# A change to a kernel

A Trainium2 kernel in Tile for eight cores. Each change is traced through the code before it is run; then its result is given, and at the end why.

## The inputs

From the reference program:

~~~python
D_MODEL = 2048
BATCH = 1
SEQ = 256
DEPTH = 1
D_MIX = D_MODEL
A_HEADS = 4
A_HEAD_DIM = 128
A_VDIM = 2 * A_HEAD_DIM
A_WIDTH = A_HEADS * A_VDIM
Q_BLOCK = 128
M_HEADS = 4
M_QK_DIM = 128
M_VDIM = 256
M_WIDTH = M_HEADS * M_VDIM
M_CHUNK = 128
CONV_K = 4
GATE_CAP = 15.0
D_FF = 256 * ((8 * D_MODEL // 3 + 255) // 256)
EPS = 1e-6
SPLIT_SIZES = [
    A_HEADS * 2 * A_HEAD_DIM,
    A_HEADS * 2 * A_HEAD_DIM,
    A_WIDTH,
    M_HEADS * M_QK_DIM,
    M_HEADS * M_QK_DIM,
    M_WIDTH,
    M_WIDTH,
    M_HEADS,
    M_HEADS,
]
N_IN = sum(SPLIT_SIZES)
kernel_name = 'hymba_style_diffattn_mlstm_macaron'
_drawn_inputs = setup_float32
def setup_float32(seed: int = 0) -> dict:
    key = jax.random.key(0)
    ks = jax.random.split(key, 24)
    f32 = jnp.float32
    def nrm(k, shape, scale):
        return jax.random.normal(k, shape, f32) * scale
    def gain(k, shape):
        return 1.0 + 0.02 * jax.random.normal(k, shape, f32)
    f_bias = jnp.linspace(3.0, 6.0, M_HEADS, dtype=f32)[None, :] + nrm(ks[13], (DEPTH, M_HEADS), 0.1)
    return {
        'x': nrm(ks[0], (BATCH, SEQ, D_MODEL), 1.0),
        'ffn1_norm': gain(ks[1], (DEPTH, D_MODEL)),
        'ffn1_w_gate': nrm(ks[2], (DEPTH, D_MODEL, D_FF), D_MODEL ** -0.5),
        'ffn1_w_up': nrm(ks[3], (DEPTH, D_MODEL, D_FF), D_MODEL ** -0.5),
        'ffn1_w_down': nrm(ks[4], (DEPTH, D_FF, D_MODEL), D_FF ** -0.5),
        'mix_norm': gain(ks[5], (DEPTH, D_MODEL)),
        'w_in': nrm(ks[6], (DEPTH, D_MODEL, N_IN), D_MODEL ** -0.5),
        'lam_q1': nrm(ks[7], (DEPTH, A_HEAD_DIM), 0.1),
        'lam_k1': nrm(ks[8], (DEPTH, A_HEAD_DIM), 0.1),
        'lam_q2': nrm(ks[9], (DEPTH, A_HEAD_DIM), 0.1),
        'lam_k2': nrm(ks[10], (DEPTH, A_HEAD_DIM), 0.1),
        'attn_head_norm': gain(ks[11], (DEPTH, A_HEADS, A_VDIM)),
        'conv_w': nrm(ks[12], (DEPTH, CONV_K, 1, 2 * M_HEADS * M_QK_DIM), CONV_K ** -0.5),
        'conv_b': nrm(ks[14], (DEPTH, 2 * M_HEADS * M_QK_DIM), 0.01),
        'b_igate': nrm(ks[15], (DEPTH, M_HEADS), 0.1),
        'b_fgate': f_bias,
        'mlstm_head_norm': gain(ks[16], (DEPTH, M_HEADS, M_VDIM)),
        'w_out': nrm(ks[17], (DEPTH, D_MIX, D_MODEL), D_MIX ** -0.5),
        'ffn2_norm': gain(ks[18], (DEPTH, D_MODEL)),
        'ffn2_w_gate': nrm(ks[19], (DEPTH, D_MODEL, D_FF), D_MODEL ** -0.5),
        'ffn2_w_up': nrm(ks[20], (DEPTH, D_MODEL, D_FF), D_MODEL ** -0.5),
        'ffn2_w_down': nrm(ks[21], (DEPTH, D_FF, D_MODEL), D_FF ** -0.5),
        'final_norm': gain(ks[22], (D_MODEL,)),
    }
def setup_float32(seed=0):
    import zlib
    import numpy as np
    out = dict(_drawn_inputs(seed))
    spreads = {}
    factors = {'ffn1_norm': 5.133,
     'mix_norm': 2.869,
     'lam_k1': 3.802,
     'lam_q2': 3.709,
     'attn_head_norm': 142.518,
     'conv_b': 64.0,
     'b_igate': 200.0,
     'mlstm_head_norm': 188.994,
     'ffn2_norm': 28.343,
     'final_norm': 22.564}
    for name, (base, spread) in spreads.items():
        noise = np.random.default_rng([zlib.crc32(name.encode()), seed]).standard_normal(out[name].shape)
        drawn = base * np.exp(spread * noise) if base else spread * noise
        out[name] = __import__('jax').numpy.asarray(drawn.astype(out[name].dtype))
    for name, factor in factors.items():
        out[name] = (out[name] * factor).astype(out[name].dtype)
    return out
def setup_inputs():
    return {k: jnp.asarray(v).astype(jnp.bfloat16) for k, v in setup_float32(0).items()}
~~~

## The kernel

This version passes the check below. Parts that the changes do not touch are left out, as marked.

~~~python
import numpy as np
import concourse.bass as bass
from concourse import mybir
BF = mybir.dt.bfloat16
F32 = mybir.dt.float32
F16 = mybir.dt.float16
AF = mybir.ActivationFunctionType
OP = mybir.AluOpType
AX = mybir.AxisListType
ALL8 = ("core_a", "core_b", "hbm")
HEAD = ("core_b", "hbm")
def input_shard_spec():
# ... lines 13 to 26 left out
def kernel(tc, ins, outs):
    nc = tc.nc
    PE, V, S, P = nc.tensor, nc.vector, nc.scalar, nc.gpsimd
    out = outs[0]
    EPS = 1e-6
    D = 2048
    NEG = -1.0e30
    SC = 128.0 ** -0.5
    LAM_INIT = 0.2
    HSC = 1.0 / 16
    XSC = 1.0 / 16
    SYNC_DEP = mybir.DependencyInfo(mybir.DependencyClass.Sync, mybir.DependencyReason.DATA)
    table = np.zeros((8, 128, 12), np.float32)
# ... lines 40 to 45 left out
    with (
        tc.sbuf_pool(name="one", bufs=1) as one,
        tc.sbuf_pool(name="wrk", bufs=2) as wrk,
        tc.psum_pool(name="acc", bufs=4) as accp,
        tc.psum_pool(name="mx", bufs=4) as mxp,
    ):
        def acc(shape, dt=F32):
# ... lines 53 to 58 stand in the diff
            if len(stream) >= depth:
# ... lines 60 to 79 stand in the diff
            for a in range(2):
                nc.sync.dma_start(
                    out=xin[a][:, cq * 1024:(cq + 1) * 1024],
                    in_=xsrc[:, a, cq * 1024:(cq + 1) * 1024])
        xload(0)
# ... lines 85 to 99 left out
        WA1, WB1 = gu_tiles()
# ... lines 101 to 110 left out
        flags = one.tile([128, 12], F32, name="flags")
# ... lines 112 to 117 left out
        wload(wd1[0:64, 5, :], wd1s[640:704, :])
        wi = ins["w_in"][0].rearrange("(k p) c -> p k c", p=128)
        WT = one.tile([128, 16, 512], BF, name="WT")
        WV = one.tile([128, 16, 264], BF, name="WV")
        off0 = nc.s_assert_within(hh * 128 * (2 - tt) + tt * 3072, 0, 3456)
# ... lines 123 to 135 stand in the diff
        maskT = one.tile([128, 128], F32, name="maskT")
        maskN = one.tile([128, 128], BF, name="maskN")
        def sel(t, init, op, fill, cm, st):
            P.memset(t[:], init)
# ... lines 140 to 146 left out
        onesf = one.tile([128, 128], F32, name="onesf")
# ... lines 148 to 150 left out
        negbig = one.tile([128, 128], F32, name="negbig")
        V.memset(negbig[:], NEG)
        epst = one.tile([128, 1], F32, name="epst")
        V.memset(epst[:], EPS)
        epsx = one.tile([128, 1], F32, name="epsx")
# ... lines 156 to 175 left out
        RB = [one.tile([128, 8, 256], F16, name="RB%d" % a) for a in range(2)]
        XS = [[one.tile([128, 256], BF if s else F16, name="XS%d%d" % (s, a)) for a in range(2)] for s in range(2)]
        XG0 = [one.tile([128, 8, 256], F16, name="XG0%d" % a) for a in range(2)]
        XF = [one.tile([128, 8, 258], BF, name="XF%d" % a) for a in range(2)]
        XG = [[t[:] for t in XG0], [t[:, :, 0:256] for t in XF]]
        SS = [[one.tile([1, 128], F32, name="SS%d%d" % (s, a)) for a in range(2)] for s in range(2)]
        SG = [[one.tile([8, 128], F32, name="SG%d%d" % (s, a)) for a in range(2)] for s in range(2)]
        YS = [one.tile([128, 256], BF, name="YS%d" % a) for a in range(2)]
        YG = [t[:].bitcast(BF) for t in RB]
        HS = [[one.tile([128, 256], BF, name="HS%d%d" % (a, g)) for g in range(2)]
# ... lines 186 to 191 left out
        shared = [t[:] for t in (*RB, *XG0, *XF, *SG[0], *SG[1])] + [HG[a][g] for a in range(2) for g in (2, 3)]
        with tc.collective(replica_groups=[list(range(8))], shared_outs=shared, sems=24) as cc:
            sem_iter = iter(cc.sems)
            def gather(dst, src, pat="R p f -> S p R f", whole=None, kind="repeat"):
# ... lines 196 to 205 stand in the diff
            V.tensor_copy(g1[:], pA[:])
            xT = one.tile([128, 16, 256], F16, name="xT", tag="xT")
            def transposes(kg):
                pt = mx([128, 2, 256], BF)
                for kk in range(2):
                    for a in range(2):
                        k = kg * 2 + kk
                        PE.transpose(pt[:, kk, a * 128:(a + 1) * 128], xin[a][:, k * 128:(k + 1) * 128], identb[:])
# ... lines 214 to 237 stand in the diff
                    PE.matmul(pr[:], lhsT=onesf[:], rhs=dg[:], start=True, stop=True)
                    V.tensor_copy(Rb1[:, a * 128:(a + 1) * 128], pr[:])
            def silu_mul(hdst, pg, pu, R, shape, tagx, sc=1.0):
# ... lines 241 to 251 stand in the diff
                for i in range(2):
# ... lines 253 to 259 stand in the diff
                    for j in range(2):
# ... lines 261 to 301 stand in the diff
                for j in range(5):
                    yield wload(wd2[:, j * 8:(j + 1) * 8, :], wd2s[j * 128:(j + 1) * 128, :, :])
                wd2h = wd2s[640:704].rearrange("q (i b) c -> q b i c", b=2)
                yield wload(wd2[0:64, 40:44, :], wd2h[:, 0])
                yield wload(wd2[64:128, 40:44, :], wd2h[:, 1])
            loads2 = load_2()
            def release(n, inst):
                for i in range(n):
                    d = next(loads2, None)
                    if d is not None and i == 0:
                        tc.add_manual_dep(d.ins, inst.ins.name, SYNC_DEP, reason="after exchange")
# ... lines 313 to 334 left out
            nlam = one.tile([128, 1], F32, name="nlam")
# ... lines 336 to 343 left out
            yA = one.tile([128, 2], F32, name="yA")
            V.tensor_scalar(out=yA[:], in0=pb[:, 4:6], scalar1=flags[:, 0:1], scalar2=1.0 - LAM_INIT, op0=OP.mult, op1=OP.mult)
            yB = one.tile([128, 2], F32, name="yB")
# ... lines 347 to 351 left out
            def down1(a, q0):
                ta = slice(a * 128, (a + 1) * 128)
# ... lines 354 to 371 left out
            def send_x(s, a, psrc, scale, gcol):
                ta = slice(a * 128, (a + 1) * 128)
                V.scalar_tensor_tensor(out=XR[:, :, ta], in0=psrc, scalar=scale, in1=XR[:, :, ta], op0=OP.mult, op1=OP.add)
                V.tensor_tensor(out=XS[s][a][:].rearrange("p (i t) -> p i t", i=2), in0=XR[:, :, ta],
                                in1=pb[:, gcol:gcol + 2].unsqueeze(2).to_broadcast([128, 2, 128]), op=OP.mult)
# ... lines 377 to 388 stand in the diff
                if nat:
                    PE.matmul(pr[:, 128:129], lhsT=SG[s][a][:], rhs=onesf[0:8, 0:1], start=True, stop=True)
# ... lines 391 to 420 stand in the diff
            for a in range(2):
                V.memset(Vt[a][:, 256:257], 1.0)
            CN = one.tile([128, 257], BF, name="CN")
# ... lines 424 to 467 stand in the diff
                V.tensor_scalar(out=th[:], in0=e2[:], scalar1=-30.0, scalar2=15.0, op0=OP.mult, op1=OP.add)
# ... lines 469 to 479 stand in the diff
                cm = sc1(a, "cm", 2)
                V.tensor_copy(cm[:], pcm[:])
                u = sc1(a, "u")
# ... lines 483 to 489 stand in the diff
                        PE.matmul(pc[:, c, :], lhsT=dgw[:, c * 4 + j, :], rhs=T4[:, c, a * 128 + j:a * 128 + j + 128], start=(j == 0), stop=(j == 3))
# ... lines 491 to 497 stand in the diff
                        diag = kb == a
                        o = pS[:, c, kb * 128:(kb + 1) * 128]
# ... lines 500 to 664 stand in the diff
                    pt = acc([128, 2, 2, 128])
                    for j in range(2):
                        for i in range(2):
                            for k in range(16):
                                PE.matmul(pt[:, i, j, :], lhsT=W[:, k, i, j * 128:(j + 1) * 128], rhs=xk(k), start=(k == 0), stop=(k == 15))
                    silu_mul(HS[a][g][:].rearrange("p (j t) -> p j t", j=2), pt[:, 0], pt[:, 1], R2, [128, 2, 128], "")
                    gather(HG[a][g], HS[a][g][:])
                pt = acc([128, 2, 128])
# ... lines 673 to 681 stand in the diff
                    PE.transpose(pxn[:, i, :], XR[:, i, a * 128:(a + 1) * 128], identf[:])
                xn = one.tile([128, 256], F32, name="xn%d" % a)
                S.copy(xn[:], pxn[:].rearrange("p i t -> p (i t)"))
                pd = acc([128, 256])
# ... lines 686 to 698 left out
                S.activation(jf[:], x3[:], AF.Square, accum_out=sq3[:])
                V.tensor_copy(FS[a][:, 256:257], sq3[:])
                V.tensor_tensor(out=FS[a][:, 257:258], in0=sq3[:], in1=FS[a][:, 256:257], op=OP.subtract)
                gather(FG[a][:], FS[a][:])
# ... lines 703 to 718 stand in the diff
~~~

## The check

Each version is built for the chip and then run in the instruction-level simulator with its race detector on. The run must end, and the outputs must be finite and agree with the reference within bounds. A version can fail by a data race, a semaphore race, a deadlock, NaN or inf, wrong values, a read of memory that it has not written, or a refusal by the build. The simulator fills memory that was never written with NaN and refuses most reads of bytes that still belong to an earlier tile. Tile gives a tile its slot at its first write; tiles of one tag take their slots in the order in which the code first writes them, while other ready work may be reordered; a deadlock over slots is found when the kernel is built.

## Change 1, to the kernel above

~~~diff
--- before.py
+++ after.py
@@ -53,6 +53,9 @@
             return accp.tile(shape, dt, name="acc", tag="acc")
         def mx(shape, dt=F32):
             return mxp.tile(shape, dt, name="mx", tag="mx")
+        ET = mybir.EngineType
+        region = tc.manual_schedule(engines={ET.PE, ET.DVE, ET.Activation, ET.SP, ET.Pool})
+        region.__enter__()
         stream = []
         def wload(dst, src, depth=3):
             d = nc.sync.dma_start(out=dst, in_=src)
@@ -60,20 +63,12 @@
                 tc.add_manual_dep(d.ins, stream[-depth].ins.name, SYNC_DEP, reason="pace")
             stream.append(d)
             return d
-        ORDER = mybir.DependencyInfo(mybir.DependencyClass.NoSync, mybir.DependencyReason.DATA)
-        def table(n, after=None):
-            t = S.add_instruction(mybir.InstLoadActFuncSet(name=nc.get_next_instruction_name(), act_func_set_id=n, ins=[], outs=[]))
-            t = getattr(t, "ins", t)
-            if after is not None:
-                tc.add_manual_dep(t, after.ins.name, ORDER, reason="table")
-            return t
-        def behind(i, t):
-            tc.add_manual_dep(i.ins, t.name, ORDER, reason="table")
-            return i
+        def table(n):
+            S.add_instruction(mybir.InstLoadActFuncSet(name=nc.get_next_instruction_name(), act_func_set_id=n, ins=[], outs=[]))
         LNEXP, SILU = 6, 18
         stgA = one.tile([16, 128], BF, name="stgA")
         nc.scalar.dma_start(out=stgA[:], in_=ins["ffn1_norm"][0].rearrange("(k i) -> k i", i=128))
-        t0 = table(LNEXP)
+        table(LNEXP)
         xin = [one.tile([128, D], BF, name="xin%d" % a, tag="xa%d" % a) for a in range(2)]
         xsrc = ins["x"][0].rearrange("(a p) c -> p a c", p=128)
         def xload(cq):
@@ -123,13 +118,14 @@
         off1 = nc.s_assert_within(hh * 128 * (2 - tt) + tt * 3456 + 128, 0, 3968)
         off2 = hh * 256 + tt * 4096 + 1024
         off4 = hh * 256 + tt * 2048 + 2048
-        wload(WT[:, :, 0:128], wi[:, :, bass.ds(off0, 128)])
-        wload(WT[:, :, 128:256], wi[:, :, bass.ds(off1, 128)])
-        for k in range(0, 16, 8):
-            wload(WT[:, k:k + 8, 256:512], wi[:, k:k + 8, bass.ds(off2, 256)])
         for k in range(0, 16, 8):
             wload(WV[:, k:k + 8, 0:256], wi[:, k:k + 8, bass.ds(off4, 256)])
         wload(WV[:, :, 256:264], wi[:, :, 6144:6152])
+        for k in range(0, 16, 8):
+            wload(WT[:, k:k + 8, 0:128], wi[:, k:k + 8, bass.ds(off0, 128)])
+            wload(WT[:, k:k + 8, 128:256], wi[:, k:k + 8, bass.ds(off1, 128)])
+        for k in range(0, 16, 8):
+            wload(WT[:, k:k + 8, 256:512], wi[:, k:k + 8, bass.ds(off2, 256)])
         identb = one.tile([128, 128], BF, name="identb")
         identf = one.tile([128, 128], F32, name="identf")
         tri = one.tile([128, 128], F32, name="tri")
@@ -196,10 +192,12 @@
                 s = next(sem_iter)
                 n = cc.remote_dma_broadcast_einops(dst, src, remote_sem=s, **{kind: pat})
                 cc.wait_inc(s, n, acquire=[whole if whole is not None else dst])
-            MS = tc.manual_schedule
-            ET = mybir.EngineType
-            start_region = MS(engines={ET.PE, ET.DVE, ET.Activation})
-            start_region.__enter__()
+            def warm(n, w=512, rhs=None):
+                for _ in range(n):
+                    pw = mx([128, w])
+                    PE.matmul(pw[:], lhsT=identb[:], rhs=rhs if rhs is not None else wo[:, 0:2, :].rearrange("p k c -> p (k c)"),
+                              start=True, stop=True)
+            warm(16, 128, identb[:])
             pA = mx([128, 16], BF)
             PE.transpose(pA[:, :], stgA[:], identb[0:16, 0:16])
             g1 = one.tile([128, 16], F32, name="g1")
@@ -214,24 +212,24 @@
                 V.tensor_tensor(out=xT[:, kg * 2, :], in0=pt[:, 0, :], in1=g1[:, kg * 2:kg * 2 + 1].to_broadcast([128, 256]), op=OP.mult)
                 S.activation(xT[:, kg * 2 + 1, :], pt[:, 1, :], AF.Identity, scale=g1[:, kg * 2 + 1:kg * 2 + 2])
             Rb1 = one.tile([128, 256], F32, name="Rb1")
+            ss4 = one.tile([128, 2, 2], F32, name="ss4")
+            def square(q, a):
+                junk = wrk.tile([128, 1024], BF, name="junk", tag="E1", bufs=1)
+                S.activation(junk[:], xin[a][:, q * 1024:(q + 1) * 1024], AF.Square, accum_out=ss4[:, a, q:q + 1])
             def x_stats():
-                ss4 = one.tile([128, 2, 2], F32, name="ss4")
-                for q in range(2):
-                    for a in range(2):
-                        junk = wrk.tile([128, 1024], BF, name="junk", tag="E1", bufs=1)
-                        S.activation(junk[:], xin[a][:, q * 1024:(q + 1) * 1024], AF.Square, accum_out=ss4[:, a, q:q + 1])
                 ssx = one.tile([128, 2], F32, name="ssx")
                 V.tensor_tensor(out=ssx[:], in0=ss4[:, :, 0], in1=ss4[:, :, 1], op=OP.add)
                 lnx = one.tile([128, 2], F32, name="lnx")
-                behind(S.activation(lnx[:], ssx[:], AF.Ln, scale=1.0 / D, bias=epst[:]), t0)
+                S.activation(lnx[:], ssx[:], AF.Ln, scale=1.0 / D, bias=epst[:])
                 rx = one.tile([128, 2], F32, name="rx")
-                rxi = S.activation(rx[:], lnx[:], AF.Exp, scale=-0.5)
+                S.activation(rx[:], lnx[:], AF.Exp, scale=-0.5)
+                table(SILU)
                 dgs = []
                 for a in range(2):
                     dg = wrk.tile([128, 128], F32, name="dg", tag="dg")
                     V.tensor_scalar(out=dg[:], in0=identf[:], scalar1=rx[:, a:a + 1], scalar2=None, op0=OP.mult)
                     dgs.append(dg)
-                return table(SILU, rxi), dgs
+                return dgs
             def x_rows(dgs):
                 for a, dg in enumerate(dgs):
                     pr = mx([128, 128])
@@ -241,11 +239,10 @@
                 gp = wrk.tile(shape, F32, name="gp", tag="gp" + tagx)
                 V.tensor_tensor(out=gp[:], in0=pg, in1=R, op=OP.mult)
                 e = wrk.tile(shape, F32, name="e", tag="e" + tagx)
-                act = S.activation(e[:], gp[:], AF.Silu)
+                S.activation(e[:], gp[:], AF.Silu)
                 gu = wrk.tile(shape, F32, name="gu", tag="gp" + tagx)
                 V.scalar_tensor_tensor(out=gu[:], in0=pu, scalar=sc, in1=R, op0=OP.mult, op1=OP.mult)
                 V.tensor_tensor(out=hdst, in0=gu[:], in1=e[:], op=OP.mult)
-                return act
             hT = one.tile([128, 6, 256], F16, name="hT")
             V.memset(hT[64:128, 5, :], 0.0)
             def gu_mm(pt, W, c0, k, xk, f0=0, n=256):
@@ -253,7 +250,7 @@
                     PE.matmul(pt[:, i, f0:f0 + n], lhsT=W[:, k, i, c0:c0 + 128], rhs=xk,
                               start=(k == 0 and i == 0), stop=(k == 15), skip_group_check=True)
             def ffn1_evac(j, pt):
-                return silu_mul(hT[:, j, :], pt[:, 0, :], pt[:, 1, :], Rb1[:], [128, 256], "", HSC)
+                silu_mul(hT[:, j, :], pt[:, 0, :], pt[:, 1, :], Rb1[:], [128, 256], "", HSC)
             pts = [acc([128, 2, 256]) for _ in range(2)]
             def first_tiles(k0, k1):
                 for k in range(k0, k1):
@@ -261,41 +258,53 @@
                         gu_mm(pts[j], WA1, j * 128, k, xT[:, k, :])
             for kg in range(4):
                 transposes(kg)
+            square(0, 0)
             first_tiles(0, 4)
+            square(0, 1)
             for kg in range(4, 8):
                 transposes(kg)
                 first_tiles(2 * kg - 4, 2 * kg - 2)
-            t1, dgs = x_stats()
+            square(1, 0)
+            square(1, 1)
+            dgs = x_stats()
             first_tiles(12, 16)
+            p5 = acc([128, 256])
+            p2 = acc([128, 2, 256])
+            def half_tile(k0, k1):
+                for k in range(k0, k1):
+                    for i in range(2):
+                        PE.matmul(p5[i * 64:(i + 1) * 64, :], lhsT=WB1[:, k, i, 384:448], rhs=xT[:, k, :],
+                                  start=(k == 0), stop=(k == 15), skip_group_check=True)
+            def tile_b(j, pt, k0, k1):
+                for k in range(k0, k1):
+                    gu_mm(pt, WB1, (j - 2) * 128, k, xT[:, k, :])
+            half_tile(0, 4)
+            tile_b(2, p2, 0, 4)
             x_rows(dgs)
-            start_region.__exit__(None, None, None)
-            pe_region = MS(engines={ET.PE})
-            pe_region.__enter__()
-            behind(ffn1_evac(0, pts[0]), t1)
+            ffn1_evac(0, pts[0])
             ffn1_evac(1, pts[1])
-            p5 = acc([128, 256])
-            for k in range(16):
-                for i in range(2):
-                    PE.matmul(p5[i * 64:(i + 1) * 64, :], lhsT=WB1[:, k, i, 384:448], rhs=xT[:, k, :],
-                              start=(k == 0), stop=(k == 15), skip_group_check=True)
+            half_tile(4, 8)
+            tile_b(2, p2, 4, 8)
+            p3 = acc([128, 2, 256])
+            tile_b(3, p3, 0, 8)
+            p4 = acc([128, 2, 256])
+            tile_b(4, p4, 0, 8)
+            half_tile(8, 12)
+            for j, pt in ((2, p2), (3, p3), (4, p4)):
+                tile_b(j, pt, 8, 12)
+            half_tile(12, 16)
             silu_mul(hT[0:64, 5, :], p5[0:64, :], p5[64:128, :], Rb1[0:64, :], [64, 256], "h", HSC)
-            p2 = acc([128, 2, 256])
-            for k in range(16):
-                gu_mm(p2, WB1, 0, k, xT[:, k, :])
-            ffn1_evac(2, p2)
-            for j in (3, 4):
-                p34 = acc([128, 2, 256])
-                for k in range(16):
-                    gu_mm(p34, WB1, (j - 2) * 128, k, xT[:, k, :])
-                last = ffn1_evac(j, p34)
-            t2 = table(LNEXP, last)
+            for j, pt in ((2, p2), (3, p3), (4, p4)):
+                tile_b(j, pt, 12, 16)
+                ffn1_evac(j, pt)
+            table(LNEXP)
             wo = one.tile([128, 16, 256], BF, name="wo", tag="xT")
             wos = ins["w_out"][0].rearrange("(k p) c -> p k c", p=128)
-            for k in range(0, 16, 8):
-                wload(wo[:, k:k + 8, :], wos[:, k:k + 8, :])
             WA2, WB2 = gu_tiles()
             wd2 = one.tile([128, 44, 256], BF, name="wd2", tag="wd")
             def load_2():
+                for k in range(0, 16, 8):
+                    yield wload(wo[:, k:k + 8, :], wos[:, k:k + 8, :])
                 yield from load_a(WA2, gate2, up2, 0, 16, 8)
                 yield from load_b(WB2, gate2, up2)
                 wd2s = ins["ffn2_w_down"][0].rearrange("(r q) c -> q r c", r=8)
@@ -377,12 +386,14 @@
                 gather(XG[s][a], XS[s][a][:])
                 sq = wrk.tile([128, 2, 128], BF, name="sq", tag="sq")
                 S.activation(sq[:], XR[:, :, ta], AF.Square)
+                return sq
+            def send_stats(s, a, sq):
                 ps = mx([1, 128])
                 for i in range(2):
                     PE.matmul(ps[:], lhsT=onesb[:], rhs=sq[:, i, :], start=(i == 0), stop=(i == 1))
                 S.copy(SS[s][a][:], ps[:])
                 gather(SG[s][a][:], SS[s][a][:], "R o t -> S (R o) t")
-            def recv_stats(s, a, nat, first=None):
+            def recv_stats(s, a, nat):
                 pr = mx([128, 129])
                 PE.matmul(pr[:, 0:128], lhsT=onesf[0:8, :], rhs=SG[s][a][:], start=True, stop=True)
                 n = 128
@@ -391,30 +402,26 @@
                     n = 129
                 ln = wrk.tile([128, 129], F32, name="lnr", tag="lnr")
                 q = XSC * XSC if s == 0 else 1.0
-                li = S.activation(ln[:, 0:n], pr[:, 0:n], AF.Ln, scale=q / D, bias=epsx[:] if s == 0 else epst[:])
-                if first is not None:
-                    behind(li, first)
+                S.activation(ln[:, 0:n], pr[:, 0:n], AF.Ln, scale=q / D, bias=epsx[:] if s == 0 else epst[:])
                 Rb = one.tile([128, 129], F32, name="Rb%d%d" % (s, a))
-                return Rb, S.activation(Rb[:, 0:n], ln[:, 0:n], AF.Exp, scale=-0.5)
-            def warm(n):
-                for _ in range(n):
-                    pw = mx([128, 512])
-                    PE.matmul(pw[:], lhsT=identb[:], rhs=wo[:, 0:2, :].rearrange("p k c -> p (k c)"), start=True, stop=True)
+                S.activation(Rb[:, 0:n], ln[:, 0:n], AF.Exp, scale=-0.5)
+                return Rb
             def sum1(a):
                 pS = acc([128, 2, 128])
                 for r in range(8):
                     PE.matmul(pS[:].rearrange("p i t -> p (i t)"), lhsT=identb[:], rhs=RB[a][:, r, :], start=(r == 0), stop=(r == 7))
-                send_x(0, a, pS[:], 0.5 / HSC, 0)
+                return send_x(0, a, pS[:], 0.5 / HSC, 0)
             for a, q0 in ((0, 0), (0, 2), (1, 0)):
                 for _ in down1(a, q0):
                     pass
             dn = down1(1, 2)
             next(dn)
             next(dn)
-            sum1(0)
+            sq0 = sum1(0)
             for _ in dn:
                 pass
-            warm(10)
+            send_stats(0, 0, sq0)
+            warm(6)
             T4 = one.tile([128, 4, 259], F16, name="T4")
             V.memset(T4[:, :, 0:3], 0.0)
             Vt = [one.tile([128, 257], F16, name="Vt%d" % a) for a in range(2)]
@@ -424,44 +431,28 @@
             m1 = one.tile([128, 1], F32, name="m1")
             Yg = [None, None]
             gates = [None, None]
-            def w_in(a):
-                xg = XG[0][a]
-                def xk(k):
-                    return xg[:, k // 2, (k % 2) * 128:(k % 2 + 1) * 128]
-                pV = acc([128, 264])
+            def sc1(a, nm, w=1):
+                return one.tile([128, w], F32, name="%s_%d" % (nm, a))
+            G = [{}, {}]
+            def xk(a, k):
+                return XG[0][a][:, k // 2, (k % 2) * 128:(k % 2 + 1) * 128]
+            def pv(a):
+                G[a]["pV"] = pV = acc([128, 264])
                 for k in range(16):
-                    mm = PE.matmul(pV[:], lhsT=xk(k), rhs=WV[:, k, :], start=(k == 0), stop=(k == 15))
+                    mm = PE.matmul(pV[:], lhsT=xk(a, k), rhs=WV[:, k, :], start=(k == 0), stop=(k == 15))
                     if k == 0:
-                        release(4 if a == 0 else 99, mm)
-                    if k % 8 == 7:
-                        yield
-                Rb, _ = recv_stats(0, a, True, t2 if a == 0 else None)
+                        release(6 if a == 0 else 99, mm)
+            def gate(a):
+                Rb = recv_stats(0, a, True)
+                pV = G[a]["pV"]
                 g8 = wrk.tile([128, 8], F32, name="g8", tag="g8")
                 V.scalar_tensor_tensor(out=g8[:], in0=pV[:, 256:264], scalar=Rb[:, 128:129], in1=bc[:, 2:10], op0=OP.mult, op1=OP.add)
                 V.tensor_tensor(out=g8[:], in0=g8[:], in1=flags[:, 4:12], op=OP.mult)
-                g2 = one.tile([128, 2], F32, name="g2_%d" % a)
-                V.reduce_sum(g2[:], g8[:].rearrange("p (i h) -> p i h", i=2), axis=AX.X)
-                gates[a] = g2
-                gate_chain(a)
+                e2 = sc1(a, "e2", 2)
+                V.reduce_sum(e2[:], g8[:].rearrange("p (i h) -> p i h", i=2), axis=AX.X)
+                V.tensor_scalar(out=e2[:], in0=e2[:], scalar1=600.0, scalar2=-600.0, op0=OP.min, op1=OP.max)
+                S.activation(e2[:], e2[:], AF.Exp, scale=2.0 / 15.0)
                 S.activation(Vt[a][:, 0:256], pV[:, 0:256], AF.Identity, scale=Rb[:, 128:129])
-                yield
-                for h in range(2):
-                    pT = acc([128, 2, 128])
-                    for g in range(2):
-                        for k in range(16):
-                            PE.matmul(pT[:, g, :], lhsT=WT[:, k, (2 * h + g) * 128:(2 * h + g + 1) * 128], rhs=xk(k), start=(k == 0), stop=(k == 15))
-                            if k % 8 == 7:
-                                yield
-                    V.tensor_tensor(out=T4[:, 2 * h:2 * h + 2, 3 + a * 128:3 + (a + 1) * 128], in0=pT[:],
-                                    in1=Rb[:, 0:128].unsqueeze(1).to_broadcast([128, 2, 128]), op=OP.mult)
-                    yield
-            def sc1(a, nm, w=1):
-                return one.tile([128, w], F32, name="%s_%d" % (nm, a))
-            GS = [{}, {}]
-            def gate_chain(a):
-                e2 = sc1(a, "e2", 2)
-                V.tensor_scalar(out=e2[:], in0=gates[a][:], scalar1=600.0, scalar2=-600.0, op0=OP.min, op1=OP.max)
-                S.activation(e2[:], e2[:], AF.Exp, scale=2.0 / 15.0)
                 V.tensor_scalar(out=e2[:], in0=e2[:], scalar1=1.0, scalar2=None, op0=OP.add)
                 V.reciprocal(e2[:], e2[:])
                 th = sc1(a, "th", 2)
@@ -469,11 +460,17 @@
                 lnv = sc1(a, "lnv")
                 S.activation(lnv[:], th[:, 1:2], AF.Exp, scale=-1.0)
                 S.activation(lnv[:], lnv[:], AF.Ln, bias=1.0)
-                GS[a]["th"], GS[a]["lnv"] = th, lnv
-            def mixer(a):
-                ta = slice(3 + a * 128, 3 + (a + 1) * 128)
-                K = 128 * (a + 1)
-                th, lnv = GS[a]["th"], GS[a]["lnv"]
+                G[a].update(Rb=Rb, th=th, lnv=lnv)
+            def tproj(a, g, k0=0, k1=16):
+                if g % 2 == 0 and k0 == 0:
+                    G[a]["pT"] = acc([128, 2, 128])
+                for k in range(k0, k1):
+                    PE.matmul(G[a]["pT"][:, g % 2, :], lhsT=WT[:, k, g * 128:(g + 1) * 128], rhs=xk(a, k), start=(k == 0), stop=(k == 15))
+            def tevac(a, h):
+                V.tensor_tensor(out=T4[:, 2 * h:2 * h + 2, 3 + a * 128:3 + (a + 1) * 128], in0=G[a]["pT"][:],
+                                in1=G[a]["Rb"][:, 0:128].unsqueeze(1).to_broadcast([128, 2, 128]), op=OP.mult)
+            def cum(a):
+                th, lnv = G[a]["th"], G[a]["lnv"]
                 pcm = mx([128, 2])
                 PE.matmul(pcm[:, 0:1], lhsT=tri[:], rhs=lnv[:], start=True, stop=True)
                 PE.matmul(pcm[:, 1:2], lhsT=onesf[:], rhs=lnv[:], start=True, stop=True)
@@ -483,7 +480,33 @@
                 V.tensor_tensor(out=u[:], in0=th[:, 0:1], in1=cm[:, 0:1], op=OP.add)
                 du = wrk.tile([128, 128], F32, name="du", tag="du", bufs=1)
                 V.tensor_scalar(out=du[:], in0=identf[:], scalar1=u[:], scalar2=None, op0=OP.mult)
-                yield
+                G[a].update(cm=cm, u=u, du=du)
+            def decay(a):
+                cm, u = G[a]["cm"], G[a]["u"]
+                pU = mx([128, 128])
+                PE.matmul(pU[:], lhsT=onesf[:], rhs=G[a]["du"][:], start=True, stop=True)
+                Mb = one.tile([128, 128], F32, name="Mb%d" % a)
+                V.tensor_tensor_scan(out=Mb[:], data0=pU[:], data1=negbig[:], initial=(0.0 if a == 0 else m1[:]), op0=OP.max, op1=OP.max)
+                ar = wrk.tile([128, 128], F32, name="ar", tag="ar", bufs=1)
+                V.tensor_tensor(out=ar[:], in0=maskT[:], in1=Mb[:], op=OP.subtract)
+                Dm = wrk.tile([128, 128], F32, name="Dm", tag="Dm", bufs=1)
+                S.activation(Dm[:], ar[:], AF.Exp, bias=u[:])
+                mj = wrk.tile([128, 128], F32, name="mj", tag="mj", bufs=1)
+                mn = sc1(a, "mn")
+                V.scalar_tensor_tensor(out=mj[:], in0=Mb[:], scalar=1.0, in1=identf[:], op0=OP.mult, op1=OP.mult, accum_out=mn[:])
+                em = sc1(a, "em")
+                S.activation(em[:], mn[:], AF.Exp, scale=-1.0, bias=cm[:, 0:1])
+                G[a].update(Dm=Dm, em=em)
+                if a == 0:
+                    V.tensor_tensor(out=m1[:], in0=Mb[:, 127:128], in1=cm[:, 1:2], op=OP.subtract)
+                    nM = sc1(a, "nM")
+                    V.tensor_scalar(out=nM[:], in0=Mb[:, 127:128], scalar1=-1.0, scalar2=None, op0=OP.mult)
+                    G[a]["ws"] = ws = sc1(a, "ws")
+                    S.activation(ws[:], u[:], AF.Exp, bias=nM[:])
+                else:
+                    G[a]["gM"] = gM = wrk.tile([128, 128], F32, name="gM", tag="gM", bufs=1)
+                    S.activation(gM[:], Mb[:], AF.Exp, scale=-1.0, bias=m1[:])
+            def conv(a):
                 pc = mx([128, 2, 128])
                 for c in range(2):
                     for j in range(4):
@@ -491,7 +514,45 @@
                 z = wrk.tile([128, 2, 128], F32, name="z", tag="z", bufs=1)
                 V.tensor_tensor(out=z[:], in0=pc[:], in1=pb[:, 16:18].unsqueeze(2).to_broadcast([128, 2, 128]), op=OP.add)
                 V.tensor_scalar(out=z[:], in0=z[:], scalar1=-80.0, scalar2=None, op0=OP.max)
-                yield
+                ez = wrk.tile([128, 2, 128], F32, name="ez", tag="ez", bufs=1)
+                S.activation(ez[:], z[:], AF.Exp, scale=-1.0)
+                S.activation(ez[:], ez[:], AF.Ln, bias=1.0)
+                S.activation(ez[:], ez[:], AF.Exp, scale=-1.0)
+                G[a]["z"], G[a]["ez"] = z, ez
+            def qk_mul(a):
+                G[a]["qk"] = qk = one.tile([128, 2, 128], BF, name="qk%d" % a)
+                V.tensor_tensor(out=qk[:], in0=G[a]["z"][:], in1=G[a]["ez"][:], op=OP.mult)
+            def mscore(a):
+                qk = G[a]["qk"]
+                pK = mx([128, 128])
+                PE.matmul(pK[:], lhsT=qk[:, 1, :], rhs=qk[:, 0, :], start=True, stop=True)
+                G[a]["sw"] = sw = wrk.tile([128, 128], BF, name="sw", tag="sw", bufs=1)
+                V.scalar_tensor_tensor(out=sw[:], in0=pK[:], scalar=SC, in1=G[a]["Dm"][:], op0=OP.mult, op1=OP.mult)
+                if a == 0:
+                    pk = mx([128, 128], BF)
+                    PE.transpose(pk[:], qk[:, 1, :], identb[:])
+                    G[a]["kn"] = kn = wrk.tile([128, 128], BF, name="kn", tag="kn", bufs=1)
+                    S.activation(kn[:], pk[:], AF.Identity, scale=G[a]["ws"][:])
+                else:
+                    G[a]["qg"] = qg = wrk.tile([128, 128], BF, name="qg", tag="qg", bufs=1)
+                    V.scalar_tensor_tensor(out=qg[:], in0=qk[:, 0, :], scalar=SC, in1=G[a]["gM"][:], op0=OP.mult, op1=OP.mult)
+            def state():
+                pC = mx([128, 257])
+                PE.matmul(pC[:], lhsT=G[0]["kn"][:], rhs=Vt[0][:], start=True, stop=True)
+                S.copy(CN[:], pC[:])
+            def mread(a):
+                G[a]["pN"] = pN = acc([128, 257])
+                if a == 1:
+                    PE.matmul(pN[:], lhsT=G[a]["qg"][:], rhs=CN[:], start=True, stop=False)
+                PE.matmul(pN[:], lhsT=G[a]["sw"][:], rhs=Vt[a][:], start=(a == 0), stop=True)
+                G[a]["den"] = den = sc1(a, "den")
+                V.scalar_tensor_tensor(out=den[:], in0=pN[:, 256:257], scalar=-1.0, in1=G[a]["em"][:], op0=OP.mult, op1=OP.max)
+                V.tensor_tensor(out=den[:], in0=pN[:, 256:257], in1=den[:], op=OP.max)
+                V.reciprocal(den[:], den[:])
+                V.tensor_tensor(out=den[:], in0=den[:], in1=flags[:, 1:2], op=OP.mult)
+            def scores(a):
+                ta = slice(3 + a * 128, 3 + (a + 1) * 128)
+                K = 128 * (a + 1)
                 pS = mx([128, 2, K])
                 for c in range(2):
                     for kb in range(a + 1):
@@ -500,165 +561,138 @@
                         PE.matmul(o, lhsT=T4[:, c, ta], rhs=T4[:, 2 + c, 3 + kb * 128:3 + (kb + 1) * 128], start=True, stop=not diag)
                         if diag:
                             PE.matmul(o, lhsT=identb[:], rhs=maskN[:], start=False, stop=True)
-                pU = mx([128, 128])
-                PE.matmul(pU[:], lhsT=onesf[:], rhs=du[:], start=True, stop=True)
-                yield
-                ez = wrk.tile([128, 2, 128], F32, name="ez", tag="ez", bufs=1)
-                S.activation(ez[:], z[:], AF.Exp, scale=-1.0)
-                S.activation(ez[:], ez[:], AF.Ln, bias=1.0)
-                S.activation(ez[:], ez[:], AF.Exp, scale=-1.0)
-                mxs = sc1(a, "mxs", 2)
-                V.reduce_max(mxs[:], pS[:], axis=AX.X)
                 nm = sc1(a, "nm", 2)
-                V.tensor_scalar(out=nm[:], in0=mxs[:], scalar1=-SC, scalar2=None, op0=OP.mult)
-                E = wrk.tile([128, 2, K], F32, name="E", tag="E%d" % a, bufs=1)
+                V.reduce_max(nm[:], pS[:], axis=AX.X)
+                V.tensor_scalar(out=nm[:], in0=nm[:], scalar1=-SC, scalar2=None, op0=OP.mult)
+                E = wrk.tile([128, 2, K], F16, name="E", tag="E%d" % a, bufs=1)
                 sm = sc1(a, "sm", 2)
                 for c in range(2):
                     S.activation(E[:, c, :], pS[:, c, :], AF.Exp, scale=SC, bias=nm[:, c:c + 1], accum_out=sm[:, c:c + 1])
-                Mb = one.tile([128, 128], F32, name="Mb%d" % a)
-                V.tensor_tensor_scan(out=Mb[:], data0=pU[:], data1=negbig[:], initial=(0.0 if a == 0 else m1[:]), op0=OP.max, op1=OP.max)
-                ar = wrk.tile([128, 128], F32, name="ar", tag="ar", bufs=1)
-                V.tensor_tensor(out=ar[:], in0=maskT[:], in1=Mb[:], op=OP.subtract)
-                Dm = wrk.tile([128, 128], F32, name="Dm", tag="Dm", bufs=1)
-                S.activation(Dm[:], ar[:], AF.Exp, bias=u[:])
-                qk = one.tile([128, 2, 128], BF, name="qk%d" % a)
-                V.tensor_tensor(out=qk[:], in0=z[:], in1=ez[:], op=OP.mult)
-                if a == 0:
-                    V.tensor_tensor(out=m1[:], in0=Mb[:, 127:128], in1=cm[:, 1:2], op=OP.subtract)
+                G[a]["E"], G[a]["sm"] = E, sm
+            def out_gate(a):
+                ta = slice(3 + a * 128, 3 + (a + 1) * 128)
+                G[a]["eo"] = eo = wrk.tile([128, 2, 128], F32, name="eo", tag="eo", bufs=1)
+                V.tensor_scalar(out=eo[:], in0=T4[:, 2:4, ta], scalar1=-80.0, scalar2=None, op0=OP.max)
+                S.activation(eo[:], eo[:], AF.Exp, scale=-1.0)
+                S.activation(eo[:], eo[:], AF.Ln, bias=1.0)
+                S.activation(eo[:], eo[:], AF.Exp, scale=-1.0)
+            def out_gain(a):
+                eo = G[a]["eo"]
+                for i in range(2):
+                    V.tensor_scalar(out=eo[:, i, :], in0=eo[:, i, :], scalar1=yB[:, i:i + 1], scalar2=yA[:, i:i + 1], op0=OP.mult, op1=OP.add)
+            def weights(a):
+                E, sm = G[a]["E"], G[a]["sm"]
                 rs = sc1(a, "rs", 2)
                 V.reciprocal(rs[:], sm[:])
-                s2 = sc1(a, "s2")
-                V.tensor_tensor(out=s2[:], in0=rs[:, 1:2], in1=nlam[:], op=OP.mult)
-                V.tensor_scalar(out=E[:, 1, :], in0=E[:, 1, :], scalar1=s2[:], scalar2=None, op0=OP.mult)
-                wb = wrk.tile([128, K], BF, name="wb", tag="wb%d" % a, bufs=1)
-                V.scalar_tensor_tensor(out=wb[:], in0=E[:, 0, :], scalar=rs[:, 0:1], in1=E[:, 1, :], op0=OP.mult, op1=OP.add)
-                yield
-                pK = mx([128, 128])
-                PE.matmul(pK[:], lhsT=qk[:, 1, :], rhs=qk[:, 0, :], start=True, stop=True)
-                sw = wrk.tile([128, 128], BF, name="sw", tag="sw", bufs=1)
-                V.scalar_tensor_tensor(out=sw[:], in0=pK[:], scalar=SC, in1=Dm[:], op0=OP.mult, op1=OP.mult)
-                if a == 1:
-                    gM = wrk.tile([128, 128], F32, name="gM", tag="gM", bufs=1)
-                    S.activation(gM[:], Mb[:], AF.Exp, scale=-1.0, bias=m1[:])
-                    qg = wrk.tile([128, 128], BF, name="qg", tag="qg", bufs=1)
-                    V.scalar_tensor_tensor(out=qg[:], in0=qk[:, 0, :], scalar=SC, in1=gM[:], op0=OP.mult, op1=OP.mult)
-                if a == 0:
-                    nM = sc1(a, "nM")
-                    V.tensor_scalar(out=nM[:], in0=Mb[:, 127:128], scalar1=-1.0, scalar2=None, op0=OP.mult)
-                    ws = sc1(a, "ws")
-                    S.activation(ws[:], u[:], AF.Exp, bias=nM[:])
-                    pk = mx([128, 128], BF)
-                    PE.transpose(pk[:], qk[:, 1, :], identb[:])
-                    kn = wrk.tile([128, 128], BF, name="kn", tag="kn", bufs=1)
-                    S.activation(kn[:], pk[:], AF.Identity, scale=ws[:])
-                    pC = mx([128, 257])
-                    PE.matmul(pC[:], lhsT=kn[:], rhs=Vt[0][:], start=True, stop=True)
-                    S.copy(CN[:], pC[:])
-                yield
-                pw = mx([128, a + 1, 128], BF)
+                dw = wrk.tile([128, 2, 128], F16, name="dw", tag="dw", bufs=1)
+                V.tensor_scalar(out=dw[:, 0, :], in0=identb[:], scalar1=rs[:, 0:1], scalar2=None, op0=OP.mult)
+                V.tensor_scalar(out=dw[:, 1, :], in0=identb[:], scalar1=rs[:, 1:2], scalar2=nlam[:], op0=OP.mult, op1=OP.mult)
+                pw = mx([128, a + 1, 128])
                 for kb in range(a + 1):
-                    PE.transpose(pw[:, kb, :], wb[:, kb * 128:(kb + 1) * 128], identb[:])
-                wT = wrk.tile([128, a + 1, 128], BF, name="wT", tag="wT%d" % a, bufs=1)
+                    for c in range(2):
+                        PE.matmul(pw[:, kb, :], lhsT=E[:, c, kb * 128:(kb + 1) * 128], rhs=dw[:, c, :], start=(c == 0), stop=(c == 1))
+                G[a]["wT"] = wT = wrk.tile([128, a + 1, 128], F16, name="wT", tag="wT%d" % a, bufs=1)
                 S.copy(wT[:], pw[:])
-                pN = mx([128, 257])
-                if a == 1:
-                    PE.matmul(pN[:], lhsT=qg[:], rhs=CN[:], start=True, stop=False)
-                PE.matmul(pN[:], lhsT=sw[:], rhs=Vt[a][:], start=(a == 0), stop=True)
-                mj = wrk.tile([128, 128], F32, name="mj", tag="mj", bufs=1)
-                mn = sc1(a, "mn")
-                V.scalar_tensor_tensor(out=mj[:], in0=Mb[:], scalar=1.0, in1=identf[:], op0=OP.mult, op1=OP.mult, accum_out=mn[:])
-                em = sc1(a, "em")
-                S.activation(em[:], mn[:], AF.Exp, scale=-1.0, bias=cm[:, 0:1])
-                den = sc1(a, "den")
-                V.scalar_tensor_tensor(out=den[:], in0=pN[:, 256:257], scalar=-1.0, in1=em[:], op0=OP.mult, op1=OP.max)
-                V.tensor_tensor(out=den[:], in0=pN[:, 256:257], in1=den[:], op=OP.max)
-                V.reciprocal(den[:], den[:])
-                V.tensor_tensor(out=den[:], in0=den[:], in1=flags[:, 1:2], op=OP.mult)
-                yield
+            def attend(a):
+                wT = G[a]["wT"]
                 pO = mx([128, 256])
                 for kb in range(a + 1):
                     PE.matmul(pO[:], lhsT=wT[:, kb, :], rhs=Vt[kb][:, 0:256], start=(kb == 0), stop=(kb == a))
                 yn = wrk.tile([128, 256], F32, name="yn", tag="yn", bufs=1)
                 V.tensor_scalar(out=yn[:], in0=pO[:], scalar1=flags[:, 0:1], scalar2=None, op0=OP.mult)
-                yb = wrk.tile([128, 256], BF, name="yb", tag="yb")
-                V.scalar_tensor_tensor(out=yb[:], in0=pN[:, 0:256], scalar=den[:], in1=yn[:], op0=OP.mult, op1=OP.add)
+                G[a]["yb"] = yb = wrk.tile([128, 256], BF, name="yb", tag="yb")
+                V.scalar_tensor_tensor(out=yb[:], in0=G[a]["pN"][:, 0:256], scalar=G[a]["den"][:], in1=yn[:], op0=OP.mult, op1=OP.add)
                 ss = sc1(a, "ss")
                 jk = wrk.tile([128, 256], BF, name="jk", tag="jk")
                 S.activation(jk[:], yb[:], AF.Square, accum_out=ss[:])
                 S.activation(ss[:], ss[:], AF.Ln, scale=1.0 / 256, bias=epst[:])
                 S.activation(ss[:], ss[:], AF.Exp, scale=-0.5)
-                dr = wrk.tile([128, 128], BF, name="dr", tag="dr")
+                G[a]["dr"] = dr = wrk.tile([128, 128], BF, name="dr", tag="dr")
                 V.tensor_scalar(out=dr[:], in0=identb[:], scalar1=ss[:], scalar2=None, op0=OP.mult)
-                eo = wrk.tile([128, 2, 128], F32, name="eo", tag="eo", bufs=1)
-                V.tensor_scalar(out=eo[:], in0=T4[:, 2:4, ta], scalar1=-80.0, scalar2=None, op0=OP.max)
-                S.activation(eo[:], eo[:], AF.Exp, scale=-1.0)
-                S.activation(eo[:], eo[:], AF.Ln, bias=1.0)
-                S.activation(eo[:], eo[:], AF.Exp, scale=-1.0)
-                for i in range(2):
-                    V.tensor_scalar(out=eo[:, i, :], in0=eo[:, i, :], scalar1=yB[:, i:i + 1], scalar2=yA[:, i:i + 1], op0=OP.mult, op1=OP.add)
-                yield
+            def send_y(a):
                 py = mx([128, 2, 128])
                 for i in range(2):
-                    PE.matmul(py[:, i, :], lhsT=yb[:, i * 128:(i + 1) * 128], rhs=dr[:], start=True, stop=True)
-                V.tensor_tensor(out=YS[a][:].rearrange("p (i t) -> p i t", i=2), in0=py[:], in1=eo[:], op=OP.mult)
+                    PE.matmul(py[:, i, :], lhsT=G[a]["yb"][:, i * 128:(i + 1) * 128], rhs=G[a]["dr"][:], start=True, stop=True)
+                V.tensor_tensor(out=YS[a][:].rearrange("p (i t) -> p i t", i=2), in0=py[:], in1=G[a]["eo"][:], op=OP.mult)
                 gather(YG[a], YS[a][:])
-                yield
-            def w_out(a):
-                po = acc([128, 2, 128])
-                for i in range(2):
-                    for k in range(16):
-                        PE.matmul(po[:, i, :], lhsT=wo[:, k, i * 128:(i + 1) * 128],
-                                  rhs=YG[a][:, k // 2, (k % 2) * 128:(k % 2 + 1) * 128], start=(k == 0), stop=(k == 15))
-                    yield
-                send_x(1, a, po[:], 1.0, 2)
-                yield
-            def step(g, n=1):
-                for _ in range(n):
-                    next(g, None)
-            def drain(g):
-                for _ in g:
-                    pass
-            w0, w1 = w_in(0), w_in(1)
-            step(w0, 5)
-            sum1(1)
-            drain(w0)
-            m0 = mixer(0)
-            step(m0, 3)
-            step(w1, 3)
-            step(m0)
-            step(w1, 3)
-            step(m0)
-            step(w1, 2)
-            step(m0)
-            step(w1, 1)
-            step(m0)
-            step(w1, 1)
-            step(m0)
-            drain(w1)
-            m1g = mixer(1)
-            o0, o1 = w_out(0), w_out(1)
-            step(m1g, 3)
-            drain(m0)
-            step(m1g, 4)
-            step(o0)
-            step(m1g)
-            drain(o0)
-            drain(m1g)
+            def w_out(a, i):
+                if i == 0:
+                    G[a]["po"] = acc([128, 2, 128])
+                for k in range(16):
+                    PE.matmul(G[a]["po"][:, i, :], lhsT=wo[:, k, i * 128:(i + 1) * 128],
+                              rhs=YG[a][:, k // 2, (k % 2) * 128:(k % 2 + 1) * 128], start=(k == 0), stop=(k == 15))
+            pv(0)
+            gate(0)
+            tproj(0, 0)
+            sq1 = sum1(1)
+            cum(0)
+            tproj(0, 1)
+            tevac(0, 0)
+            decay(0)
+            send_stats(0, 1, sq1)
+            tproj(0, 2, 0, 8)
+            conv(0)
+            tproj(0, 2, 8, 16)
+            qk_mul(0)
+            tproj(0, 3, 0, 8)
+            mscore(0)
+            tproj(0, 3, 8, 16)
+            tevac(0, 1)
+            state()
+            mread(0)
+            scores(0)
+            out_gate(0)
+            pv(1)
+            out_gain(0)
+            weights(0)
+            gate(1)
+            tproj(1, 0, 0, 8)
+            attend(0)
+            tproj(1, 0, 8, 16)
+            cum(1)
+            tproj(1, 1)
+            tevac(1, 0)
+            decay(1)
+            send_y(0)
+            tproj(1, 2, 0, 8)
+            conv(1)
+            tproj(1, 2, 8, 16)
+            qk_mul(1)
+            tproj(1, 3, 0, 8)
+            mscore(1)
+            tproj(1, 3, 8, 16)
+            tevac(1, 1)
+            scores(1)
+            mread(1)
+            out_gate(1)
+            weights(1)
+            w_out(0, 0)
+            out_gain(1)
+            attend(1)
+            w_out(0, 1)
+            sq0 = send_x(1, 0, G[0]["po"][:], 1.0, 2)
+            send_y(1)
+            send_stats(1, 0, sq0)
             warm(8)
-            drain(o1)
-            def ffn2_gu(a, tbl):
-                Rb, ri = recv_stats(1, a, False, tbl)
-                ts = table(SILU, ri)
+            w_out(1, 0)
+            w_out(1, 1)
+            sq1 = send_x(1, 1, G[1]["po"][:], 1.0, 2)
+            def ffn2_gu(a):
+                table(LNEXP)
+                Rb = recv_stats(1, a, False)
+                table(SILU)
                 xg = XG[1][a]
                 R2 = Rb[:, 0:128].unsqueeze(1).to_broadcast([128, 2, 128])
                 def xk(k):
                     return xg[:, k // 2, (k % 2) * 128:(k % 2 + 1) * 128]
+                if a == 0:
+                    send_stats(1, 1, sq1)
                 ph = acc([128, 128])
                 for k in range(16):
                     for i in range(2):
                         PE.matmul(ph[i * 64:(i + 1) * 64, :], lhsT=WB2[:, k, i, 384:448], rhs=xk(k),
                                   start=(k == 0), stop=(k == 15), skip_group_check=True)
-                behind(silu_mul(HS[a][3][:], ph[0:64, :], ph[64:128, :], Rb[0:64, 0:128], [64, 128], "h"), ts)
+                silu_mul(HS[a][3][:], ph[0:64, :], ph[64:128, :], Rb[0:64, 0:128], [64, 128], "h")
                 gather(HG[a][3][0:64, 1:9, :], HS[a][3][:], whole=HG[a][3])
                 gather(HG[a][3][64:128, 0:8, :], HS[a][3][:], whole=HG[a][3])
                 for g, (W, c0) in enumerate(((WA2, 0), (WB2, 0))):
@@ -673,9 +707,8 @@
                 for i in range(2):
                     for k in range(16):
                         PE.matmul(pt[:, i, :], lhsT=WB2[:, k, i, 256:384], rhs=xk(k), start=(k == 0), stop=(k == 15))
-                last = silu_mul(HS[a][2][:], pt[:, 0, :], pt[:, 1, :], Rb[:, 0:128], [128, 128], "h")
+                silu_mul(HS[a][2][:], pt[:, 0, :], pt[:, 1, :], Rb[:, 0:128], [128, 128], "h")
                 gather(HG[a][2], HS[a][2][:])
-                return last
             def ffn2_down(a):
                 pxn = mx([128, 2, 128])
                 for i in range(2):
@@ -703,16 +736,17 @@
             def final(a):
                 st = sc1(a, "fst")
                 V.reduce_sum(st[:], FG[a][:, :, 256:258], axis=AX.XY)
-                behind(S.activation(st[:], st[:], AF.Ln, scale=1.0 / D, bias=epst[:]), t5)
+                S.activation(st[:], st[:], AF.Ln, scale=1.0 / D, bias=epst[:])
                 S.activation(st[:], st[:], AF.Exp, scale=-0.5)
                 ot = one.tile([128, 8, 256], BF, name="ot%d" % a, tag="xa%d" % a)
                 V.tensor_scalar(out=ot[:], in0=FG[a][:, :, 0:256], scalar1=st[:], scalar2=None, op0=OP.mult)
                 nc.sync.dma_start(out=out[0, a * 128:(a + 1) * 128, 0:1024], in_=ot[:, 0:4, :].rearrange("p r c -> p (r c)"))
                 nc.scalar.dma_start(out=out[0, a * 128:(a + 1) * 128, 1024:2048], in_=ot[:, 4:8, :].rearrange("p r c -> p (r c)"))
-            ffn2_gu(0, None)
-            t5 = table(LNEXP, ffn2_gu(1, None))
+            ffn2_gu(0)
+            ffn2_gu(1)
+            table(LNEXP)
             ffn2_down(0)
             ffn2_down(1)
             final(0)
             final(1)
-            pe_region.__exit__(None, None, None)
+        region.__exit__(None, None, None)
~~~

### Trace

1. The hunks, in the diff's order.
 - One `manual_schedule` region over PE, DVE, Activation, SP and Pool opens before the first load and closes at the end. `table` loses its ordering edges, and `behind` disappears.
 - The WV loads move before the WT loads, and WT columns 0:256 load in k halves.
 - `warm(n, w, rhs)` moves up. It writes `mx` tiles and is called once with `identb`.
 - `ss4` and `square` split the statistics (tag `E1`). ffn1 is reordered into `half_tile` and `tile_b` over four `acc` banks.
 - The two `wo` loads (tag `xT`) move into the generator `load_2`.
 - `send_stats` is split from `send_x`. `warm(10)` becomes `warm(6)`, and `release(4` becomes `release(6`.
 - `w_in` and `mixer` become straight functions. `E` becomes F16, `dw` is new, and `pN` moves to tag `acc`.
 - ffn2 and the final part lose their table edges.

2. Table edges. ACT is in the region and its queue is strict FIFO by the Trainium skill's PSUM page. `table(LNEXP)` is issued before `AF.Ln` in `x_stats`; `table(SILU)` comes after the `rx` Exp and before `ffn1_evac(0, ...)`. The next `table(LNEXP)` follows the evacuations of tiles 2, 3 and 4 and precedes `recv_stats` in `gate(0)`. `ffn2_gu` reloads LNEXP and then SILU for each a, and the last LNEXP precedes `final`. The removed edges are replaced by program order in the region.

3. WV and WT loads. The two k halves 0:8 and 8:16 of both 128-column blocks, plus 256:512, cover `WT[:, :, 0:512]`. WV gets 0:256 and 256:264. Every byte that `pv` and `tproj` read still has a writer.

4. First warm-up. `warm(16, 128, identb[:])` passes `rhs`, so the conditional expression never evaluates `wo`, which has no tile yet at that line. It takes 16 turns of 4 `mx` slots, with nothing reading them, so each slot frees after its matmul.

5. ffn1 banks. `pts[0]`, `pts[1]`, `p5` and `p2` take the four `acc` slots. `p3` is first written after `ffn1_evac(0)` and `ffn1_evac(1)`, which are issued earlier and need only `x_rows` and completed `first_tiles(12, 16)`. `p4` takes the next freed slot. k runs over 0:4, 4:8, 8:12 and 12:16 for p5 and p2, and 0:8, 8:12 and 12:16 for p3 and p4, so 16 trips each. In a full tile, `start` is set only at `k == 0 and i == 0`, and i=1 lands on cleared bits. In `p5` the halves are at partitions 0 and 64, different quadrants. The accumulation is sound.

6. `wo`. The tile is made by `wo = one.tile([128, 16, 256], BF, name="wo", tag="xT")`. Before, `wload(wo[:, k:k + 8, :], ...)` ran at that very place for k=0 and 8. Now those lines are the first two yields of `load_2`. A generator body does not run at `loads2 = load_2()`; it advances only at `next(loads2, None)` in `release`. Who calls `release` first?

7. The printed call is in `pv`: `if k == 0: release(6 if a == 0 else 99, mm)`. Its six loads begin with `wo` k=0 and k=8. `pv(0)` is called after the helper definitions, long after the ffn1 down projection.

8. Which reads of `wo` come earlier? The sequence is `for _ in dn: pass`, `send_stats(0, 0, sq0)`, `warm(6)`. Here `rhs` is None, so each of the six matmuls has `rhs=wo[:, 0:2, :].rearrange("p k c -> p (k c)")`, that is 512 columns of rows k=0 and 1. At that point neither `wload` into `wo` has been traced. The first of them is traced only in `pv(0)`, with a manual dependency on pV's own first matmul, which comes after the warm matmuls on the in-order PE. So on every schedule the read precedes the write.

9. Could an unseen `release` come before `warm(6)`? The body of `down1` and the lines after `release` are left out, so this cannot be excluded by sight. The edge's reason is "after exchange", and down1's matmuls come before the first exchanged block is consumed. The printed call's count rises from 4 to 6, exactly the two `wo` loads. An earlier hidden call with a larger instalment would agree with that count too, but nothing printed shows one. `sum1`, `send_x` and `send_stats` are printed whole except for short gaps, and call none.

10. What do the matmuls then read? `wo` shares tag `xT` (one buffer) with `xT` [128, 16, 256] F16, 8192 bytes per partition each. With no first write, `wo` has not taken the slot; the bytes still belong to `xT`. The product `pw` is never read, so no output would become wrong, but the read itself is of unwritten bytes, or of bytes held by an earlier tile, and is refused.

11. Mixer banks. At most `pN` of a=0, `pV` of a=1 and one `pT` are live together in `acc`; `pN` frees in `attend(0)`. `weights` makes `pw` as F32 from F16 operands: `E[:, c]` transposed times a diagonal of `rs`, with `nlam` on c=1, the old `wb` transposed. `pw` for a=1 is 1024 bytes, inside a bank.

12. Other orders. `conv(0)` reads T4 channels 0:2 after `tevac(0, 0)`; `scores(0)` and `out_gate(0)` follow `tevac(0, 1)`. `state` follows `mscore(0)`, which makes `kn`, and `mread(1)` reads CN later. `send_stats(1, 1, sq1)` sits in `ffn2_gu(0)` before any `recv_stats(1, 1)`. These close.

13. Weighing. The only fault found is `warm(6)` reading `wo[:, 0:2, :]` before any load of it; it is certain on every schedule unless a hidden `release` precedes it. It should appear as a read of unwritten or foreign bytes. A refusal at build, because the tile has no slot, is the less likely form.

Verdict before the run: it reads memory that it has not written, or goes out of bounds (chance of passing: 13 in 100).

### Result

The version read memory that it had not written, or went out of bounds.

~~~text
concourse.bass_interp.WorkerFailure: Worker process crashed during simulation: 1 (exit code 1), 2 (exit code 1), 3 (exit code 1), 4 (exit code 1), 5 (exit code 1), 6 (exit code 1), 7 (exit code 1), 8 (exit code 1)
Worker 1 raised RuntimeError: Attempt to read data for sbuf tensor wo_689 (id: 98) accessed memory that's potentially conflicting with
- xT_362 (line 205, id: 67)
(The other workers' errors are in this exception's `raised`, and on stderr.)
~~~

## Trying a fix

Steps 8 and 10 found this fault: `wo_689` is what `warm(6)` reads, and `xT_362` still holds the bytes because `pv(0)` has loaded nothing yet. The repair can supply loaded data; `WT[:, 0, :]`, 512 BF columns written by earlier loads, keeps the deferred `wo` stream.

~~~diff
--- before.py
+++ after.py
@@ -422,5 +422,5 @@
                 pass
             send_stats(0, 0, sq0)
-            warm(6)
+            warm(6, rhs=WT[:, 0, :])
             T4 = one.tile([128, 4, 259], F16, name="T4")
             V.memset(T4[:, :, 0:3], 0.0)
~~~

Row k=0 of `WT` is covered by its loads at columns 0:128, 128:256 and 256:512, all issued before this read. The `mx` output stays one bank of 512 F32 values, and no tile or slot is added. `warm(8)` follows the `wo` loads and their readers in `w_out(0, ...)`. PE now waits for the WT loads earlier, but they depend on no later matmul. The large reordering and the left-out down projection may still hide a second fault. Chance of passing: 82 in 100.

The patched version passed the check.

The run confirms that loading the warm-up operand from `WT` cures the fault; it was not run on a chip. The patch keeps the deferred `wo` stream and the six matmuls. It adds a dependency on the `WT` loads: `warm(6)` must now wait for the first k half of columns 0:512. The default operand inside `warm` is another place to mend, since it stays `wo` and is safe only for calls after `pv(0)`, such as `warm(8)`. The forecast's possible second fault did not show in this check.

## Why change 1 failed

The rule is the check's: a tile takes its slot at its first write, and most reads of bytes that still belong to an earlier tile are refused. A load inside a generator is traced only when `next` reaches it, so the place of `wo = one.tile(...)` protects nothing. Before the change the two `wo` loads were traced ahead of `load_2` and of `warm(10)`, which protected the warm-up.

On a chip `pw` is never read, so stale bytes would reach no output; by the printed code only the checker objects (not run).

The trace in hindsight. The forecast of the trace was right, by the real cause. Steps 6 to 8 and 10 decided it. The figures 8192 bytes, 512 columns and six loads recount correctly. Step 7's "Its six loads begin with `wo` k=0 and k=8" holds only if no earlier hidden `release` exists, which step 9 left open; the result settles that none had loaded `wo` before the read. Step 10's "unwritten bytes, or of bytes held by an earlier tile" is narrowed to the latter. Step 13's doubt about a refusal at build is settled: the simulator raised it. Step 9 rests partly on left-out lines, and its "down1's matmuls come before the first exchanged block is consumed" is not borne out by the printed order: `sum1(0)` consumes `RB[0]` before the rest of `down1(1, 2)` is drained by `for _ in dn: pass`. The verdict does not turn on it. That the patched version passed agrees with step 13's finding of no other fault.

To carry over. When a load moves into a Python generator, find the first `next` that executes it and check that every reader of its tile, including throwaway warm-up matmuls, is traced after that, above all when the tile shares a tag with an earlier one.
